# A change to a kernel

A Trainium2 kernel in raw Bass. Each change is traced through the code before it is run; then its result is given, and at the end why.

## The inputs

From the reference program:

~~~python
D_MODEL = 2048
BATCH = 1
SEQ = 256
DEPTH = 1
HEAD_DIM = 128
N_ATT_HEADS = 8
N_KV_GROUPS = 2
HEADS_PER_GROUP = N_ATT_HEADS // N_KV_GROUPS
ATT_WIDTH = N_ATT_HEADS * HEAD_DIM
KV_WIDTH = N_KV_GROUPS * HEAD_DIM
N_CONV_GROUPS = 8
CONV_WIDTH = N_CONV_GROUPS * HEAD_DIM
MIX_WIDTH = ATT_WIDTH + CONV_WIDTH
N_MIX_GROUPS = N_ATT_HEADS + N_CONV_GROUPS
N_BRANCH = 3
CMP_BLOCK = 32
CMP_STRIDE = 16
CMP_HIDDEN = 512
SLC_BLOCK = 64
N_SELECT = 16
WINDOW = 512
Q_BLOCK = 128
CONV_K = 3
PEER_HEADS = 8
N_KEYS = 128
N_EXPERTS = N_KEYS * N_KEYS
PEER_QDIM = 256
PEER_HALF = PEER_QDIM // 2
PEER_TOPK = 16
TOKEN_CHUNK = 128
ALPHA = (2.0 * DEPTH) ** 0.25
BETA = (8.0 * DEPTH) ** -0.25
LN_EPS = 1e-5
RMS_EPS = 1e-6
NEG_INF = -1e30
FORCE_BONUS = 1e4
SPLIT_SIZES = (ATT_WIDTH, KV_WIDTH, KV_WIDTH, KV_WIDTH, KV_WIDTH, KV_WIDTH, KV_WIDTH,
               N_ATT_HEADS * N_BRANCH, CONV_WIDTH, CONV_WIDTH, CONV_WIDTH)
IN_WIDTH = sum(SPLIT_SIZES)
def setup_inputs(seed: int = 0) -> dict:
    key = jax.random.key(seed)
    ks = jax.random.split(key, 24)
    L, D = DEPTH, D_MODEL
    nrm = lambda k, shape, sc: jax.random.normal(k, shape, jnp.float32) * sc
    col_scale = np.concatenate([
        np.ones(ATT_WIDTH), np.ones(KV_WIDTH), np.full(KV_WIDTH, BETA), np.ones(KV_WIDTH),
        np.full(KV_WIDTH, BETA), np.ones(KV_WIDTH), np.full(KV_WIDTH, BETA),
        np.ones(N_ATT_HEADS * N_BRANCH), np.full(CONV_WIDTH, BETA), np.ones(CONV_WIDTH),
        np.ones(CONV_WIDTH)]).astype(np.float32)
    return {
        'x': nrm(ks[0], (BATCH, SEQ, D), 1.0),
        'w_in': nrm(ks[1], (L, D, IN_WIDTH), D ** -0.5) * jnp.asarray(col_scale),
        'cmp_k_pos': nrm(ks[2], (L, CMP_BLOCK, HEAD_DIM), 0.1),
        'cmp_k_w1': nrm(ks[3], (L, CMP_BLOCK * HEAD_DIM, CMP_HIDDEN), (CMP_BLOCK * HEAD_DIM) ** -0.5),
        'cmp_k_b1': nrm(ks[4], (L, CMP_HIDDEN), 0.01),
        'cmp_k_w2': nrm(ks[5], (L, CMP_HIDDEN, HEAD_DIM), CMP_HIDDEN ** -0.5),
        'cmp_v_pos': nrm(ks[6], (L, CMP_BLOCK, HEAD_DIM), 0.1),
        'cmp_v_w1': nrm(ks[7], (L, CMP_BLOCK * HEAD_DIM, CMP_HIDDEN), (CMP_BLOCK * HEAD_DIM) ** -0.5),
        'cmp_v_b1': nrm(ks[8], (L, CMP_HIDDEN), 0.01),
        'cmp_v_w2': nrm(ks[9], (L, CMP_HIDDEN, HEAD_DIM), CMP_HIDDEN ** -0.5),
        'conv_w': nrm(ks[10], (L, CONV_K, CONV_WIDTH), 0.5),
        'head_norm_g': 1.0 + nrm(ks[11], (L, MIX_WIDTH), 0.02),
        'w_out': nrm(ks[12], (L, MIX_WIDTH, D), BETA * MIX_WIDTH ** -0.5),
        'ln1_g': 1.0 + nrm(ks[13], (L, D), 0.02),
        'ln1_b': nrm(ks[14], (L, D), 0.01),
        'w_query': nrm(ks[15], (L, D, PEER_HEADS * PEER_QDIM), D ** -0.5),
        'sub_keys': nrm(ks[16], (L, PEER_HEADS, 2, N_KEYS, PEER_HALF), PEER_HALF ** -0.5),
        'expert_u': nrm(ks[17], (L, N_EXPERTS, D), D ** -0.5),
        'expert_v': nrm(ks[18], (L, N_EXPERTS, D), BETA),
        'ln2_g': 1.0 + nrm(ks[19], (L, D), 0.02),
        'ln2_b': nrm(ks[20], (L, D), 0.01),
    }
def setup_inputs(seed=0):
    import zlib
    import numpy as np
    out = dict(_drawn_inputs(seed))
    spreads = {}
    factors = {'cmp_k_pos': 3.051, 'cmp_k_b1': 31.207, 'cmp_v_b1': 2.96, 'ln2_g': 8.508, 'ln2_b': 16.746}
    for name, (base, spread) in spreads.items():
        noise = np.random.default_rng([zlib.crc32(name.encode()), seed]).standard_normal(out[name].shape)
        drawn = base * np.exp(spread * noise) if base else spread * noise
        out[name] = __import__('jax').numpy.asarray(drawn.astype(out[name].dtype))
    for name, factor in factors.items():
        out[name] = (out[name] * factor).astype(out[name].dtype)
    return out
~~~

## The kernel

This version passes the check below. Parts that the changes do not touch are left out, as marked.

~~~python
import concourse.bass as bass
from concourse import mybir
F32 = mybir.dt.float32
F32R = mybir.dt.float32r
BF16 = mybir.dt.bfloat16
U32 = mybir.dt.uint32
ALU = mybir.AluOpType
ACT = mybir.ActivationFunctionType
AX = mybir.AxisListType
P = 128
D = 2048
SEQ = 256
KC = D // P
HD = 128
NH, NG = 8, 2
# ... lines 16 to 23 left out
NCMP = (SEQ - 32) // 16 + 1
# ... lines 25 to 29 left out
HALF = ET // 2
ALPHA = 2.0 ** 0.25
# ... lines 32 to 36 left out
S_KV = 0
# ... lines 38 to 40 left out
S_OUT = S_GRP + NG * GRP_SLOTS
S_Q = S_OUT + 64
S_U = S_Q + 64
S_V = S_U + 4 * ET
def build(nc, x, w_in, cmp_k_pos, cmp_k_w1, cmp_k_b1, cmp_k_w2, cmp_v_pos, cmp_v_w1, cmp_v_b1, cmp_v_w2,
# ... lines 46 to 48 left out
    out_v = out[0].rearrange("(t p) d -> p t d", p=P)
# ... lines 50 to 67 left out
    K = 1024
    o_act = top[0]
    act_hi = at("act_hi", [P, KC, SEQ], F32R)
    act_lo = at("act_lo", [P, KC, SEQ], F32R)
# ... lines 72 to 77 left out
    coef = at("coef", [P, ET, SEQ], F32)
    oc = o_ring + 16 * K
    end_coef = oc + 128 * K
    xh = at("xh", [P, 2, D], F32, oc + 16 * K)
    mix_hi = at("mix_hi", [P, KC, SEQ], F32R, oc + 32 * K)
    mix_lo = at("mix_lo", [P, KC, SEQ], F32R, oc + 48 * K)
    pos = [oc + 64 * K]
    def tmp(name, shape, dt=F32):
        n = 4
        for s in shape[1:]:
            n *= s
        t = at(name, shape, dt, pos[0])
        pos[0] += (n + 31) // 32 * 32
        assert pos[0] <= oc + 112 * K, name
        return t
    kT = tmp("kT", [P, 2, SEQ])
    v_sb = tmp("v_sb", [P, 2, 2, HD])
    o_qT = pos[0]
    qT = tmp("qT", [P, R, SEQ])
# ... lines 97 to 106 left out
    cu = tmp("cu", [P, 2, SEQ + 2])
# ... lines 108 to 120 left out
    norm_g = tmp("norm_g", [P, 2, 4])
    kc_g = tmp("kc_g", [P, 16])
    vc_g = tmp("vc_g", [16, HD])
    ones = tmp("ones", [P, P])
    onerow = tmp("onerow", [1, 32])
# ... lines 126 to 132 stand in the diff
    c_sb = tmp("c_sb", [P, 2, SEQ])
    cv = tmp("cv", [P, 2, SEQ])
    y_sb = tmp("y_sb", [P, 8, SEQ])
    sq = tmp("sq", [P, 8, SEQ])
    assert pos[0] <= oc + 116 * K
# ... lines 138 to 147 left out
    ln_g = at("ln_g", [P, D], F32, oc + 112 * K)
    ln_b = at("ln_b", [P, D], F32, oc + 120 * K)
    skeys = at("skeys", [P, 16, P], F32, oc + 32 * K)
    skT = at("skT", [P, 16, P], F32, oc + 40 * K)
    qp = at("qp", [P, 2, 2, SEQ], F32, oc + 48 * K)
# ... lines 153 to 176 left out
    g_rest = rtmp("g_rest", [P, SEQ])
# ... lines 178 to 180 left out
    res = at("res", [P, 2, D], F32, o_act)
    c_hi = at("c_hi", [P, 4, SEQ], F32R, o_act + 16 * K)
    c_lo = at("c_lo", [P, 4, SEQ], F32R, o_act + 20 * K)
    l2st = at("l2st", [P, 2, 4, 6], F32, o_act + 24 * K)
    l2mv = at("l2mv", [P, 2, 2], F32, o_act + 25 * K)
    l2rs = at("l2rs", [P, 2], F32, o_act + 25 * K + 64)
    eps2 = at("eps2", [P, 1], F32, o_act + 25 * K + 128)
    ln2g_sb = at("ln2g_sb", [P, D], F32, oc)
    ln2b_sb = at("ln2b_sb", [P, D], F32, oc + 8 * K)
    ident = at("ident", [P, P], F32)
# ... lines 191 to 197 left out
    bank = [nc.alloc_psum_tensor(f"bank{i}", [P, 512], F32) for i in range(8)]
# ... lines 199 to 207 left out
    S = {n: nc.alloc_semaphore(n) for n in names}
    s_w = [nc.alloc_semaphore(f"s_w{i}") for i in range(4)]
    s_x = [nc.alloc_semaphore(f"s_x{i}") for i in range(4)]
# ... lines 211 to 213 left out
    def bview(i, *shape):
        n = 1
        for s in shape:
            n *= s
        names_ = "abc"[:len(shape)]
        if len(shape) == 1:
            return bank[i][:, 0:n]
        return bank[i][:, 0:n].rearrange("p (%s) -> p %s" % (" ".join(names_), " ".join(names_)),
                                         **dict(zip(names_, shape)))
# ... lines 223 to 225 left out
    def _(sp):
        for q in range(4):
            sp.dma_start(xh[:, :, 512 * q:512 * q + 512], x_v[:, :, 512 * q:512 * q + 512]).then_inc(s_x[q], 16)
        def load_w(c, src, after):
            if after is not None:
                sp.wait_ge(S["lo_done"], after)
# ... lines 232 to 237 left out
        with sp.Fori(0, NG) as g:
            for t in range(10):
                for hh in range(2):
                    c = 2 * t + hh
                    after = S_GRP + GRP_SLOTS * g + 4 * (c - 3) if c >= 4 else 4 + 4 * c + (S_GRP + GRP_SLOTS - 16) * g
                    if t < 2:
                        sp.wait_ge(S["lo_done"], after)
                        for b in range(2):
                            src = kv_v[t, bass.ds(g, 1), b].rearrange("g p k c -> p k (g c)")
                            sp.dma_start(w_ring[:, c % 4, :, 128 * b:128 * b + 128],
                                         src[:, 8 * hh:8 * hh + 8, :]).then_inc(s_w[c % 4], 16)
                        continue
                    col = (0, 256, C0, U0, B0, C0 + 256, U0 + 256, B0 + 256)[t - 2] + 512 * g
                    load_w(c, win_v[:, 8 * hh:8 * hh + 8, bass.ds(col, 256)], after)
        for s0, view in ((S_OUT, wout_v), (S_Q, wq_v)):
            with sp.Fori(0, 4) as j:
                for c in range(4):
                    t, hh = divmod(c, 2)
                    load_w(c, view[:, 8 * hh:8 * hh + 8, bass.ds(512 * j + 256 * t, 256)],
                           s0 + 16 * j + 4 * (c - 3))
        def load_u(t, r):
            sp.dma_start(u_ring[:, r, :], eu_v[bass.ds(t, 1)].rearrange("t p d -> p (t d)")).then_inc(s_u[r], 16)
        for r in range(2):
            sp.wait_ge(S["lo_done"], S_U - 8 + 4 * r)
            load_u(r, r)
        with sp.Fori(1, ET // 2) as j:
            for r in range(2):
                sp.wait_ge(S["u_tr"], 8 * j + 4 * r - 4)
                load_u(2 * j + r, r)
        def load_v(ps, i, r):
            sp.dma_start(v_ring[:, r, :, :],
                         ev_v[bass.ds(32 * (ps // 2) + 2 * i + r, 1), ps % 2].rearrange("q p e d -> p (q e) d")
                         ).then_inc(s_v[r], 16)
        for r in range(2):
            sp.wait_ge(S["u_tr"], 4 * ET - 4 + 4 * r)
            load_v(0, 0, r)
        sp.wait_ge(S["slot_used"], S_V)
        sp.dma_start(res[:, :, :], h_v).then_inc(S["s_res"], 16)
        for ps in range(4):
            if ps == 3:
                sp.wait_ge(S["slot_used"], S_V + 2 * 128)
                for row, src in ((ln2g_sb, ln2_g), (ln2b_sb, ln2_b)):
                    sp.dma_start(row[:, :], src.partition_broadcast(P).rearrange("p a d -> p (a d)")
                                 ).then_inc(S["s_ln2row"], 16)
            with sp.Fori(1 if ps == 0 else 0, 16) as i:
# ... lines 283 to 292 stand in the diff
        pool.drain()
        nc.gpsimd.affine_select(out=ident[:, :], in_=ident[:, :], compare_op=ALU.not_equal, fill=1.0,
                                base=0, pattern=[[-1, P]], channel_multiplier=1).then_inc(S["s_ident"], 1)
        for c in range(4):
            pool.dma_start(w1_ring[:, c, :, :], w1_v[0][:, 4 * c:4 * c + 4, :]).then_inc(s_w1[c], 16)
# ... lines 298 to 313 left out
        nc.gpsimd.tensor_scalar(distc[:, :, :], distc[:, :, :], -15.5, None, ALU.add)
# ... lines 315 to 326 left out
            pool.wait_ge(S["lo_done"], S_CMP + 4 * (i - 3))
            pool.dma_start(w1_ring[:, i % 4, :, :], w1_v[i // 8][:, 4 * (i % 8):4 * (i % 8) + 4, :]
                           ).then_inc(s_w1[i % 4], 16)
        pool.wait_ge(S["lo_done"], S_CMP + 64)
        pool.dma_start(ln_g[:, :], ln1_g.partition_broadcast(P).rearrange("p a d -> p (a d)")).then_inc(S["s_lnrow"], 16)
# ... lines 332 to 338 stand in the diff
            pool.wait_ge(S["equal_ready"], n + 1)
            gate = tok_g[:, :, bass.ds(4 * n - 256 * half, 4)].unsqueeze(3).to_broadcast([P, 3, 4, HALF])
            nc.gpsimd.tensor_tensor(hotA[:, b, :, :, :], oneA[:, b, :, :].unsqueeze(1).to_broadcast([P, 3, 4, HALF]),
                                    gate, ALU.mult).then_inc(S["hot_ready"], 1)
        for half in range(2):
            with pool.Fori(0, 32) as j:
# ... lines 345 to 347 left out
    def _(pe):
        def tile(kind, acc, s, lo=0, hi=8):
            for c in range(lo, hi):
                pe.wait_ge(S["lo_done"], s + c + 1)
                r = c % 4
                for kk in range(2):
                    k = 2 * c + kk
                    for b in range(2):
                        o = bank[acc][:, 256 * b:256 * b + 256]
                        half = slice(128 * b, 128 * b + 128)
                        if kind == "T":
                            w = slice(256 * kk + 128 * b, 256 * kk + 128 * b + 128)
                            pairs = ((w_hi[:, r, w], act_hi[:, k, :]), (w_hi[:, r, w], act_lo[:, k, :]),
                                     (w_lo[:, r, w], act_hi[:, k, :]))
                        else:
                            a_hi, a_lo = (act_hi, act_lo) if kind == "V" else (mix_hi, mix_lo)
                            w = slice(256 * kk, 256 * kk + 256)
                            pairs = ((a_hi[:, k, half], w_hi[:, r, w]), (a_hi[:, k, half], w_lo[:, r, w]),
                                     (a_lo[:, k, half], w_hi[:, r, w]))
                        for n, (st, mv) in enumerate(pairs):
# ... lines 368 to 395 stand in the diff
            for k in range(KC):
                o = bank[3][:, 32 * t:32 * t + 24]
                nc.tensor.matmul(o, act_hi[:, k, tk], gw_hi[:, k, :], start=(k == 0), stop=False)
                nc.tensor.matmul(o, act_hi[:, k, tk], gw_lo[:, k, :], start=False, stop=False)
                ins = nc.tensor.matmul(o, act_lo[:, k, tk], gw_hi[:, k, :], start=False, stop=(k == KC - 1))
        ins.then_inc(S["gate_mm"], 1)
# ... lines 402 to 416 left out
        for kv in range(2):
            for m in range(4):
                o = bank[5][:, 128 * kv + 32 * m:128 * kv + 32 * m + 30]
                ins = nc.tensor.transpose(o, hid[0:30, kv, 128 * m:128 * m + 128], ident[0:30, 0:30])
        ins.then_inc(S["hidT_mm"], 1)
# ... lines 422 to 425 left out
        for g in range(NG):
            for m in range(4):
                ins = nc.tensor.matmul(bank[7][0:NCMP, 128 * g:128 * g + 128], hidT[:, 1, m, 15 * g:15 * g + 15],
                                       w2[:, 1, m, :], start=(m == 0), stop=(m == 3))
        ins.then_inc(S["cmp_mm"], 1)
        pe.wait_ge(S["cmp_ok"], 1)
        pe.wait_ge(S["gate_sig"], 1)
        with pe.Fori(0, NG) as g:
            s = S_GRP + GRP_SLOTS * g
            def score(r):
# ... lines 436 to 441 left out
                for t in range(2):
                    ins = nc.tensor.matmul(bank[3][:, 256 + 16 * t:272 + 16 * t], qT[:, r, 128 * t:128 * t + 128],
                                           kc_g[:, :], start=True, stop=True)
                ins.then_inc(S["qk_done"], 1)
            def transpose_probs(r):
# ... lines 447 to 453 left out
                for t in range(2):
                    ins = nc.tensor.transpose(bank[5][0:16, 256 + 128 * t:384 + 128 * t], scc[:, t, :], ident[:, :])
                ins.then_inc(S["pt_done"], 1)
            def attend(r):
# ... lines 458 to 465 left out
                for t, parts in ((0, parts0), (1, parts1)):
                    for n, (vv, pp) in enumerate(parts):
                        ins = nc.tensor.matmul(bank[6][:, 128 * t:128 * t + 128], vv, pp,
                                               start=(n == 0), stop=(n == len(parts) - 1))
                ins.then_inc(S["o_done"], 1)
            pe.wait_ge(S["acc_dve"], 4 * g + 1)
            tile("T", 0, s)
            pe.wait_ge(S["acc_dve"], 4 * g + 2)
            tile("V", 1, s + 8)
            pe.wait_ge(S["acc_act"], 6 * g + 1)
            tile("T", 0, s + 16)
            pe.wait_ge(S["acc_act"], 6 * g + 2)
            tile("T", 1, s + 24)
            pe.wait_ge(S["acc_act"], 6 * g + 3)
            pe.wait_ge(S["grp_ready"], g + 1)
            score(0)
            tile("T", 0, s + 32)
            transpose_probs(0)
            score(1)
            pe.wait_ge(S["acc_act"], 6 * g + 4)
            tile("T", 1, s + 40)
# ... lines 487 to 489 left out
            pe.wait_ge(S["acc_act"], 6 * g + 5)
            tile("T", 0, s + 48)
# ... lines 492 to 494 left out
            pe.wait_ge(S["acc_dve"], 4 * g + 3)
            tile("T", 1, s + 56)
            attend(2)
            transpose_probs(3)
            pe.wait_ge(S["acc_dve"], 4 * g + 4)
            tile("T", 0, s + 64)
            attend(3)
            pe.wait_ge(S["acc_act"], 6 * g + 6)
            tile("T", 1, s + 72, 0, 4)
# ... lines 504 to 510 left out
            tile("T", 1, s + 72, 4, 8)
            mean_square(3)
        pe.wait_ge(S["mix_ready"], 2 * NG - 1)
        with pe.Fori(0, 4) as j:
            for t in range(2):
                pe.wait_ge(S["acc_dve"], 1 + 4 * NG + 2 * j + t)
                tile("M", t, S_OUT + 16 * j + 8 * t, 0, 7)
                pe.wait_ge(S["mix_ready"], 2 * NG)
                tile("M", t, S_OUT + 16 * j + 8 * t, 7, 8)
        pe.wait_ge(S["s_skeys"], 16)
        for n in range(4):
            if n >= 2:
                pe.wait_ge(S["sk_ok"], n - 1)
# ... lines 524 to 534 stand in the diff
                for c in range(2):
                    ins = nc.tensor.matmul(bank[2 + b][:, 256 * t + 128 * c:256 * t + 128 * c + 128],
                                           qp[:, b, c, 128 * t:128 * t + 128],
# ... lines 538 to 552 stand in the diff
            for i in range(4):
                col = 512 * k + 128 * i
                ins = nc.tensor.transpose(bank[4 + k][:, 128 * i:128 * i + 128],
                                          u_ring[:, slot, col:col + 128], ident[:, :])
            ins.then_inc(S["u_tr"], 1)
        def gate_tokens(n, b, q0, q1):
# ... lines 559 to 562 left out
            for q in range(q0, q1):
                for part in range(3):
                    ins = nc.tensor.matmul(bank[2 + b][:, HALF * q:HALF * q + HALF], oneB[:, b, q, :],
                                           hotA[:, b, part, q, :], start=(part == 0), stop=(part == 2))
            if q1 == 4:
                ins.then_inc(S["hot_used"], 1)
        def u_body(i, gated, last):
            for c in range(16):
                tt, k = divmod(c, 4)
                if not (last and c >= 13):
# ... lines 573 to 575 left out
                if k == 0 and not (isinstance(i, int) and 4 * i + tt < 2):
                    pe.wait_ge(S["gelu_done"], 4 * i + tt - 1)
                for n in range(4):
                    dk = 4 * k + n
                    o = bank[tt % 2][:, 0:SEQ]
                    wh, wl = w_hi[:, k, 128 * n:128 * n + 128], w_lo[:, k, 128 * n:128 * n + 128]
                    nc.tensor.matmul(o, wh, act_hi[:, dk, :], start=(dk == 0), stop=False)
                    nc.tensor.matmul(o, wh, act_lo[:, dk, :], start=False, stop=False)
                    ins = nc.tensor.matmul(o, wl, act_hi[:, dk, :], start=False, stop=(dk == KC - 1))
                ins.then_inc(S["slot_used"], 1)
                if gated and c % 4 < 2:
# ... lines 587 to 592 stand in the diff
        pe.wait_ge(S["picks_ok"], 1)
        for n in range(6):
            a, t = divmod(n, 2)
            ins = nc.tensor.transpose(bank[2 + n // 4][:, 128 * (n % 4):128 * (n % 4) + 128],
                                      picks_t[:, a, t, :, :].rearrange("p h k -> p (h k)"), ident[:, :])
        ins.then_inc(S["tok_mm"], 1)
        pe.wait_ge(S["tok_ok"], 1)
        u_body(16, True, False)
        with pe.Fori(17, 31) as i:
            u_body(i, True, False)
        u_body(31, True, True)
        def v_body(ps, i, first, last):
            b0 = (4, 4, 0, 4)[ps]
            for c in range(8):
                tt, jc = divmod(c, 2)
                r = c % 4
                pe.wait_ge(S["lo_done"], S_V + 128 * ps + 8 * i + c + 1)
                if jc == 0:
                    pe.wait_ge(S["c_lo_ok"], 64 * ps + 4 * i + tt + 1)
                for t in range(2):
                    o = bank[b0 + 2 * t + jc][:, :]
                    tk = slice(128 * t, 128 * t + 128)
                    nc.tensor.matmul(o, c_hi[:, tt, tk], w_hi[:, r, :], start=first and tt == 0, stop=False)
                    nc.tensor.matmul(o, c_hi[:, tt, tk], w_lo[:, r, :], start=False, stop=False)
                    ins = nc.tensor.matmul(o, c_lo[:, tt, tk], w_hi[:, r, :], start=False,
                                           stop=last and tt == 3)
                ins.then_inc(S["slot_used"], 1)
# ... lines 620 to 623 left out
        for ps in range(4):
# ... lines 625 to 629 left out
            with pe.Fori(1, 15) as i:
# ... lines 631 to 633 left out
    def _(act):
# ... lines 635 to 648 left out
        def hi_w(s, c, n):
            for q in range(c, c + n):
                if q % 4 == 0:
                    act.wait_ge(s_w[(q // 4) % 4], s_count(s, q))
                if not (isinstance(s, int) and s + q < 4):
                    act.wait_ge(S["slot_used"], s + q - 3)
                src = w_ring[:, (q // 4) % 4, 2 * (q % 4):2 * (q % 4) + 2, :].rearrange("p k c -> p (k c)")
                nc.scalar.activation(w_hi[:, q % 4, :], src, ACT.Copy).then_inc(S["hi_done"], 1)
        def s_count(s, q):
# ... lines 658 to 670 stand in the diff
        for kv in range(2):
            act.wait_ge(S["blk_raw"], kv + 1)
            nc.scalar.activation(blk_hi[:, kv, :, :], blk[:, :, :], ACT.Copy).then_inc(S["blk_hi_ok"], 1)
        def hi_cmp(q0, q1):
            for q in range(q0, q1):
# ... lines 676 to 678 left out
                nc.scalar.activation(w_hi[:, q % 4, :], w1_ring[:, (q // 4) % 4, q % 4, :], ACT.Copy
# ... lines 680 to 691 left out
        hi_w(S_GRP, 0, 4)
        hidden(1)
        with act.Fori(0, NG) as g:
            s = S_GRP + GRP_SLOTS * g
            def expo(r, c):
# ... lines 697 to 700 left out
                hi_w(s, c, 1)
# ... lines 702 to 704 left out
                hi_w(s, c + 1, 1)
                for t in range(2):
                    ins = nc.scalar.activation(scc[:, t, 0:NCMP], scc[:, t, 0:NCMP], ACT.Exp,
                                               bias=nmx[:, 4 + t:5 + t], accum_out=sums[:, 4 + t:5 + t])
                ins.then_inc(S["exps"], 1)
                hi_w(s, c + 2, 1)
            def probs_out(r):
                act.wait_ge(S["pt_done"], R * g + r + 1)
                nc.scalar.activation(pT1[:, :, :, :].rearrange("p b c t -> p (b c t)"), bank[4][:, :], ACT.Copy
                                     ).then_inc(S["pt_act"], 1)
            def att_out(r):
                act.wait_ge(S["o_done"], R * g + r + 1)
                nc.scalar.activation(y_sb[:, r, :], bank[6][:, 0:SEQ], ACT.Copy).then_inc(S["y_att"], 1)
            def tile_out(dst, src, end, scale=1.0):
                act.wait_ge(S["slot_used"], s + end)
                nc.scalar.activation(dst, src, ACT.Copy, scale=scale).then_inc(S["acc_act"], 1)
# ... lines 721 to 741 left out
            hi_w(s, 63, 5)
            tile_out(c_sb[:, :, :], bview(1, 2, SEQ), 64)
            att_out(2)
            probs_out(3)
            hi_w(s, 68, 8)
# ... lines 747 to 751 left out
            def inverse_rms(n0, n1):
                for n in range(n0, n1):
                    act.wait_ge(S["norm_mm"], 4 * g + n + 1)
                    nc.scalar.activation(sq[:, 2 * n:2 * n + 2, :], bview(2 + n, 2, SEQ), ACT.Ln, bias=eps[:, 0:1])
                act.drain()
                for n in range(n0, n1):
                    nc.scalar.activation(sq[:, 2 * n:2 * n + 2, :], sq[:, 2 * n:2 * n + 2, :], ACT.Exp, scale=-0.5
                                         ).then_inc(S["rms_ok"], 1)
            def mix_part(k, n0, n1):
                act.wait_ge(S["mixf_ready"], 2 * g + k + 1)
                if n0 == 0:
                    nc.scalar.activation(mix_hi[:, bass.ds(R * g, R), :], y_sb[:, 0:4, :], ACT.Copy)
                    n0 = 2
                w = 2 * (n1 - n0)
                nc.scalar.activation(mix_hi[:, bass.ds(R * g + NH + 2 * n0 - 4, w), :],
                                     y_sb[:, 2 * n0:2 * n1, :], ACT.Copy).then_inc(S["mix_hi_ok"], 1)
# ... lines 768 to 771 left out
            hi_w(s, 76, 3)
            inverse_rms(0, 3)
            hi_w(s, 79, 2)
            mix_part(0, 0, 3)
            hi_w(s, 81, 3)
# ... lines 777 to 780 left out
        with act.Fori(0, 4) as j:
            hi_w(S_OUT + 16 * j, 4, 16)
        act.wait_ge(S["var_ok"], 1)
        nc.scalar.activation(lnrs[:, :], lnmv[:, :, 1], ACT.Sqrt, bias=eps[:, 1:2]).then_inc(S["std_ok"], 1)
        for n in range(4):
# ... lines 786 to 792 stand in the diff
        def score_out(h, b):
# ... lines 794 to 810 stand in the diff
            act.wait_ge(S["u_tr"], 16 * i + c + 1)
            act.wait_ge(S["slot_used"], S_U + 16 * i + c - 3)
            nc.scalar.activation(w_hi[:, c % 4, :], bank[4 + c % 4][:, :], ACT.Copy).then_inc(S["hi_done"], 1)
        def u_body(i, last):
            for tt in range(4):
                for c in range(4 * tt + 3, 4 * tt + 7):
                    if not (last and c >= 16):
                        hi_u(i, c)
                act.wait_ge(S["slot_used"], S_U + 16 * i + 4 * tt + 4)
                nc.scalar.activation(coef[:, bass.ds(4 * i + tt, 1), :].rearrange("p a t -> p (a t)"),
                                     bank[tt % 2][:, 0:SEQ], ACT.Gelu_apprx_tanh).then_inc(S["gelu_done"], 1)
# ... lines 822 to 827 stand in the diff
        nc.scalar.activation(picks[:, 2, :, :], picks[:, 2, :, :], ACT.Exp).then_inc(S["picks_exp"], 1)
        with act.Fori(16, 31) as i:
            u_body(i, False)
        u_body(31, True)
        def hi_v(ps, i, c):
# ... lines 833 to 835 left out
            tt, jc = divmod(c, 2)
            nc.scalar.activation(w_hi[:, c % 4, :], v_ring[:, tt // 2, tt % 2, 512 * jc:512 * jc + 512],
                                 ACT.Copy).then_inc(S["hi_done"], 1)
        def hi_c(ps, i, tt):
            m = 64 * ps + 4 * i + tt
            if not (isinstance(m, int) and m < 4):
                act.wait_ge(S["slot_used"], S_V + 2 * m - 6)
            nc.scalar.activation(c_hi[:, tt, :],
                                 coef[:, bass.ds(64 * (ps // 2) + 4 * i + tt, 1), :].rearrange("p a t -> p (a t)"),
                                 ACT.Copy).then_inc(S["c_hi_ok"], 1)
        def v_body(ps, i):
            for tt in range(4):
                first = tt == 0 and isinstance(i, int)
                if not first:
                    hi_c(ps, i, tt)
                for jc in range(2):
                    hi_v(ps, i, 2 * tt + jc)
                if first:
                    act.wait_ge(S["g_mul"], 64 * (ps // 2 + 1))
                    hi_c(ps, i, tt)
        for ps in range(4):
            v_body(ps, 0)
            with act.Fori(1, 16) as i:
                v_body(ps, i)
        act.wait_ge(S["var2_ok"], 1)
        nc.scalar.activation(l2rs[:, :], l2mv[:, :, 1], ACT.Sqrt, bias=eps2[:, 0:1]).then_inc(S["std2_ok"], 1)
    @block.vector
    def _(dve):
        V = nc.vector
        def lo_w(s, c, n):
            for q in range(c, c + n):
                dve.wait_ge(S["hi_done"], s + q + 1)
# ... lines 868 to 880 stand in the diff
        V.tensor_tensor(gw_lo[:, :, :], gw[:, :, :], gw_hi[:, :, :].bitcast(F32), ALU.subtract
                        ).then_inc(S["gw_ready"], 1)
        dve.drain()
        def blocks(kv):
            dve.wait_ge(S["slot_used"], S_KV + 8 * (kv + 1))
            for g in range(NG):
                for hh in range(2):
                    src = bank[kv][:, 256 * g + 16 * hh:256 * g + 16 * hh + 240].rearrange("p (n s) -> p s n", s=16)
                    add = params[:, 40 + 32 * kv + 16 * hh:56 + 32 * kv + 16 * hh].unsqueeze(2).to_broadcast([P, 16, NCMP])
                    V.tensor_tensor(blk[:, 16 * hh:16 * hh + 16, 15 * g:15 * g + 15], src, add, ALU.add)
            dve.drain().then_inc(S["blk_raw"], 1)
            dve.drain().then_inc(S["acc_dve"], 1)
        def blocks_lo(kv):
            dve.wait_ge(S["blk_hi_ok"], kv + 1)
            V.tensor_tensor(blk_lo[:, kv, :, :], blk[:, :, :], blk_hi[:, kv, :, :].bitcast(F32), ALU.subtract
                            ).then_inc(S["blk_ready"], 1)
            dve.drain()
        def lo_cmp(q0, q1):
            for q in range(q0, q1):
                dve.wait_ge(S["hi_done"], S_CMP + q + 1)
                V.tensor_tensor(w_lo[:, q % 4, :], w1_ring[:, (q // 4) % 4, q % 4, :],
                                w_hi[:, q % 4, :].bitcast(F32), ALU.subtract).then_inc(S["lo_done"], 1)
        lo_w(S_KV, 8, 4)
        blocks(0)
        lo_w(S_KV, 12, 4)
# ... lines 906 to 913 left out
        lo_w(S_GRP, 0, 4)
# ... lines 915 to 922 left out
        with dve.Fori(0, NG) as g:
# ... lines 924 to 926 left out
            V.tensor_copy(nslope_g[:, :], nslope[:, bass.ds(R * g, R)])
# ... lines 928 to 931 left out
            V.tensor_copy(vc_g[0:NCMP, :], squeeze1(vc_all[0:NCMP, bass.ds(g, 1), :])).then_inc(S["grp_ready"], 1)
            def bias(r):
# ... lines 934 to 947 left out
                V.tensor_scalar(nmx[:, :], mx[:, :], -1.0, None, ALU.mult).then_inc(S["biased"], 1)
# ... lines 949 to 965 left out
            def conv_in(b, end):
                dve.wait_ge(S["slot_used"], s + end)
                dve.wait_ge(S["acc_act"], 6 * g + 5 + (b == 0))
                V.tensor_tensor(cu[:, :, 2:SEQ + 2], bview(b, 2, SEQ), c_sb[:, :, :], ALU.mult
                                ).then_inc(S["acc_dve"], 1)
# ... lines 971 to 979 left out
            def conv_out(pair, b, end):
                dve.wait_ge(S["slot_used"], s + end)
                V.tensor_tensor(y_sb[:, 4 + 2 * pair:6 + 2 * pair, :], bview(b, 2, SEQ), cv[:, :, :], ALU.mult)
                dve.drain().then_inc(S["acc_dve"], 1)
# ... lines 984 to 1005 left out
            lo_w(s, 61, 1)
            conv_tap(0, 1)
            lo_w(s, 62, 1)
            scale(3)
            lo_w(s, 63, 1)
            conv_tap(0, 2)
            conv_out(0, 0, 56)
            lo_w(s, 64, 4)
            probs_out(3)
            lo_w(s, 68, 8)
            conv_in(0, 72)
            lo_w(s, 76, 1)
            conv_tap(1, 0)
            lo_w(s, 77, 1)
            conv_tap(1, 1)
            conv_tap(1, 2)
            lo_w(s, 78, 1)
            def normed(k, n0, n1):
                for n in range(n0, n1):
                    dve.wait_ge(S["rms_ok"], 4 * g + n + 1)
                    for b in range(2 * n, 2 * n + 2):
                        ins = V.scalar_tensor_tensor(y_sb[:, b, :], y_sb[:, b, :], norm_g[:, b // 4, b % 4:b % 4 + 1],
                                                     sq[:, b, :], ALU.mult, ALU.mult)
                ins.then_inc(S["mixf_ready"], 1)
            def mix_part(k, n0, n1):
                dve.wait_ge(S["mix_hi_ok"], 2 * g + k + 1)
                if n0 == 0:
                    V.tensor_tensor(mix_lo[:, bass.ds(R * g, R), :], y_sb[:, 0:4, :],
                                    mix_hi[:, bass.ds(R * g, R), :].bitcast(F32), ALU.subtract)
                    n0 = 2
                w = 2 * (n1 - n0)
                blocks_ = bass.ds(R * g + NH + 2 * n0 - 4, w)
                V.tensor_tensor(mix_lo[:, blocks_, :], y_sb[:, 2 * n0:2 * n1, :],
                                mix_hi[:, blocks_, :].bitcast(F32), ALU.subtract).then_inc(S["mix_ready"], 1)
            normed(0, 0, 3)
            lo_w(s, 79, 2)
            mix_part(0, 0, 3)
            lo_w(s, 81, 3)
# ... lines 1044 to 1046 left out
        with dve.Fori(0, 4) as j:
            s = S_OUT + 16 * j
            for t in range(2):
                lo_w(s, 8 * t + 4, 8)
                dve.wait_ge(S["slot_used"], s + 8 * t + 8)
# ... lines 1052 to 1081 stand in the diff
            for q in range(c, c + n):
                dve.wait_ge(S["hi_done"], S_U + 16 * i + q + 1)
                V.tensor_tensor(w_lo[:, q % 4, :], bank[4 + q % 4][:, :], w_hi[:, q % 4, :].bitcast(F32),
                                ALU.subtract).then_inc(S["lo_done"], 1)
        def top16(val, idx, src, other):
# ... lines 1087 to 1094 left out
        dve.wait_ge(S["score_ok"], 8)
        V.tensor_copy(iota16[:, :], iota[:, 0:16])
        with dve.Fori(0, 16) as i:
            lo_u(i, 0, 2)
            V.tensor_copy(rs[:, :, :], scores[:, bass.ds(i, 1), :, :].rearrange("p a c n -> p (a c) n"))
# ... lines 1100 to 1107 left out
            V.tensor_tensor(cand[:, :, :], t_val[:, 0, :].unsqueeze(2).to_broadcast([P, 16, 16]),
                            t_val[:, 1, :].unsqueeze(1).to_broadcast([P, 16, 16]), ALU.add)
# ... lines 1110 to 1148 left out
        V.tensor_tensor(picks[:, 2, :, :], picks[:, 2, :, :], psum_k[:, :].unsqueeze(2).to_broadcast([P, 16, TOPK]),
                        ALU.subtract).then_inc(S["picks_raw"], 1)
# ... lines 1151 to 1163 left out
        V.tensor_copy(g_rest[:, :], bank[3][:, 0:SEQ]).then_inc(S["tok_ok"], 1)
# ... lines 1165 to 1171 left out
        def equal(n, b, half):
            if not (isinstance(n, int) and n < 2):
                dve.wait_ge(S["hot_used"], n - 1)
            tok = bass.ds(4 * n - 256 * half, 4)
# ... lines 1176 to 1181 left out
        def gate_mul(n, b, half):
            dve.wait_ge(S["hot_used"], n + 1)
            view = coef[:, HALF * half:HALF * half + HALF, bass.ds(4 * n - 256 * half, 4)].rearrange("p k t -> p t k")
            V.tensor_tensor(view, view, bview(2 + b, 4, HALF), ALU.mult).then_inc(S["g_mul"], 1)
        dve.wait_ge(S["gelu_done"], HALF)
        def u_gated(i, done, last):
            n = 4 * i - 64
            for c in range(16):
                if c >= done:
                    lo_u(i, c, 1)
                if c % 4 == 2 and not (last and c == 14):
# ... lines 1193 to 1198 left out
        with dve.Fori(17, 31) as i:
            u_gated(i, 0, False)
        u_gated(31, 0, True)
        def lo_c(ps, i, tt):
            dve.wait_ge(S["c_hi_ok"], 64 * ps + 4 * i + tt + 1)
            tile_c = coef[:, bass.ds(64 * (ps // 2) + 4 * i + tt, 1), :].rearrange("p a t -> p (a t)")
            V.tensor_tensor(c_lo[:, tt, :], tile_c, c_hi[:, tt, :].bitcast(F32), ALU.subtract
                            ).then_inc(S["c_lo_ok"], 1)
        def v_body(ps, i):
            n = 64 + 32 * ps + 2 * i
            for c in range(8):
                tt, jc = divmod(c, 2)
                if jc == 0 and not (c == 0 and isinstance(i, int)):
                    lo_c(ps, i, tt)
                dve.wait_ge(S["hi_done"], S_V + 128 * ps + 8 * i + c + 1)
                V.tensor_tensor(w_lo[:, c % 4, :], v_ring[:, tt // 2, tt % 2, 512 * jc:512 * jc + 512],
                                w_hi[:, c % 4, :].bitcast(F32), ALU.subtract).then_inc(S["lo_done"], 1)
                if c == 1 and isinstance(i, int):
                    lo_c(ps, i, 0)
                if ps < 2 and c in (1, 5) and not (ps == 1 and isinstance(i, int) and i == 15 and c == 5):
                    equal(n + c // 4 + 1, (c // 4 + 1) % 2, 1)
                if ps < 2 and c in (4, 7):
# ... lines 1221 to 1228 stand in the diff
                    if ps < 2:
                        ins = V.scalar_tensor_tensor(cols, cols, ALPHA, acc, ALU.mult, ALU.add)
# ... lines 1231 to 1236 stand in the diff
            v_body(0, i)
        dve.wait_ge(S["s_res"], 16)
        add_pass(0)
        for ps in range(1, 4):
# ... lines 1241 to 1246 stand in the diff
                v_body(ps, 0)
                with dve.Fori(1, 15) as i:
                    v_body(ps, i)
# ... lines 1250 to 1257 stand in the diff
        'expert_v', 'ln2_g', 'ln2_b']
def kernel(**inputs):
    import numpy as _np
    import concourse.bacc as _bacc
    from concourse import mybir as _mybir
# ... lines 1263 to 1269 left out
    out = nc.dram_tensor("out_0_dram", (1, SEQ, D), _mybir.dt.float32, kind="ExternalOutput").ap()
# ... lines 1271 to 1273 left out
~~~

## The check

Each version is built for the chip and then run in the instruction-level simulator with its race detector on. The run must end, and the outputs must be finite and agree with the reference within bounds. A version can fail by a data race, a semaphore race, a deadlock, NaN or inf, wrong values, a read of memory that it has not written, or a refusal by the build. The simulator fills memory that was never written with NaN and refuses most reads of bytes that still belong to an earlier tile. The race detector takes semaphore waits and drains, with what follows from them, as order. Queue order serves between TensorE's matmuls and transposes, except in the row-tile case below; on another engine it does not order a compute instruction's write after an earlier compute instruction's read, whatever the distance. It also counts as data races, when nothing orders them, two engines on one PSUM bank and 32-partition quadrant, reads included; two matmuls from different row tiles of one tiling mode into one bank and quadrant; and two Pool instructions in which different Q7 cores both read or both write the same 16 partitions, the cores being counted from each operand's start partition. A wait on an engine's compute instruction covers its earlier compute instructions. Most reads of SBUF or PSUM bytes last written under another tensor's name are refused, padding included.

## Change 1, to the kernel above

~~~diff
--- before.py
+++ after.py
@@ -126,7 +126,7 @@
     eps = tmp("eps", [P, 2])
     b1row = tmp("b1row", [1, 2, CHID])
     gsig = tmp("gsig", [P, 2, 3 * NH])
-    lnst = tmp("lnst", [P, 2, 4, 6])
+    lnst = tmp("lnst", [P, 2, 8, 6])
     lnmv = tmp("lnmv", [P, 2, 2])
     lnrs = tmp("lnrs", [P, 2])
     assert pos[0] <= oc + 96 * K, pos[0] - oc
@@ -283,10 +283,10 @@
                 for r in range(2):
                     sp.wait_ge(S["lo_done"], S_V + 128 * ps + 8 * i + 4 * r - 4)
                     load_v(ps, i, r)
-        for t in range(2):
-            sp.wait_ge(S["final_ok"], t + 1)
-            sp.dma_start(out_v[:, t, :], res[:, t, :]).then_inc(S["s_out"], 16)
-        sp.wait_ge(S["s_out"], 32)
+        for q in range(4):
+            sp.wait_ge(S["final_ok"], q + 1)
+            sp.dma_start(out_v[:, :, 512 * q:512 * q + 512], res[:, :, 512 * q:512 * q + 512]).then_inc(S["s_out"], 16)
+        sp.wait_ge(S["s_out"], 64)
     @block.gpsimd
     def _(pool):
         nc.gpsimd.memset(ident[:, :], 0.0)
@@ -332,7 +332,7 @@
         pool.dma_start(ln_b[:, :], ln1_b.partition_broadcast(P).rearrange("p a d -> p (a d)")).then_inc(S["s_lnrow"], 16)
         pool.wait_ge(S["slot_used"], S_Q)
         pool.dma_start(skeys[:, :, :], sub_keys[0].rearrange("h c n d -> n (h c) d")).then_inc(S["s_skeys"], 16)
-        pool.wait_ge(S["ln1_done"], 2)
+        pool.wait_ge(S["ln1_done"], 4)
         pool.dma_start(h_v, xh[:, :, :]).then_inc(S["s_hspill"], 16)
         pool.wait_ge(S["s_hspill"], 16)
         def weigh(half, n, b):
@@ -368,28 +368,32 @@
                             ins = nc.tensor.matmul(o, st, mv, start=(k == 0 and b == 0 and n == 0),
                                                    stop=(k == KC - 1 and n == 2), skip_group_check=True)
                 ins.then_inc(S["slot_used"], 1)
-        def transpose_act(n0):
-            for u in range(8):
-                n = n0 + u
-                if u % 2 == 0 and n0 == 0:
-                    pe.wait_ge(s_x[u // 2], 16)
-                if u % 2 == 0 and n0:
-                    pe.wait_ge(S["ln1_done"], 2)
-                if n >= 4:
-                    pe.wait_ge(S["tr_lo"], n - 3)
-                for kk in range(2):
-                    for t in range(2):
-                        col = 128 * (2 * u + kk)
-                        ins = nc.tensor.transpose(bank[4 + u % 4][:, 256 * kk + 128 * t:256 * kk + 128 * t + 128],
-                                                  xh[:, t, col:col + 128], ident[:, :])
-                ins.then_inc(S["tr_done"], 1)
+        def transpose_unit(n0, u):
+            if u % 2 == 0 and n0 == 0:
+                pe.wait_ge(s_x[u // 2], 16)
+            if u % 2 == 0 and n0:
+                pe.wait_ge(S["ln1_done"], u // 2 + 1)
+            if n0 + u >= 4:
+                pe.wait_ge(S["tr_lo"], n0 + u - 3)
+            for kk in range(2):
+                for t in range(2):
+                    col = 128 * (2 * u + kk)
+                    ins = nc.tensor.transpose(bank[4 + u % 4][:, 256 * kk + 128 * t:256 * kk + 128 * t + 128],
+                                              xh[:, t, col:col + 128], ident[:, :])
+            ins.then_inc(S["tr_done"], 1)
+        def first_tile(n0, s):
+            transpose_unit(n0, 0)
+            transpose_unit(n0, 1)
+            for c in range(8):
+                if c + 2 < 8:
+                    transpose_unit(n0, c + 2)
+                pe.wait_ge(S["tr_lo"], n0 + c + 1)
+                tile("T", 0, s, c, c + 1)
         pe.wait_ge(S["s_ident"], 1)
-        transpose_act(0)
+        first_tile(0, S_KV)
         pe.wait_ge(S["s_small"], 16 * 7)
         nc.tensor.transpose(bank[2][:, 0:104], prow[0:104, :], ident[0:104, 0:104]).then_inc(S["params_T"], 1)
-        pe.wait_ge(S["tr_lo"], 8)
-        for t in range(2):
-            tile("T", t, S_KV + 8 * t)
+        tile("T", 1, S_KV + 8)
         pe.wait_ge(S["gw_ready"], 1)
         for t in range(2):
             tk = slice(128 * t, 128 * t + 128)
@@ -524,11 +528,9 @@
             for i in range(4):
                 ins = nc.tensor.transpose(bank[2 + n % 2][:, 128 * i:128 * i + 128], skeys[:, 4 * n + i, :], ident[:, :])
             ins.then_inc(S["sk_mm"], 1)
-        pe.wait_ge(S["ln1_done"], 2)
-        transpose_act(8)
-        pe.wait_ge(S["tr_lo"], 16)
+        pe.wait_ge(S["acc_dve"], 2 + 4 * NG + 8)
+        first_tile(8, S_Q)
         pe.wait_ge(S["sk_ok"], 4)
-        pe.wait_ge(S["acc_dve"], 2 + 4 * NG + 8)
         def scores_of(h, b):
             pe.wait_ge(S["acc_act"], 6 * NG + h + 1)
             for t in range(2):
@@ -538,15 +540,17 @@
                                            skT[:, bass.ds(2 * h + c, 1), :].rearrange("p a n -> p (a n)"),
                                            start=True, stop=True)
             ins.then_inc(S["score_mm"], 1)
-        with pe.Fori(0, 4) as j:
-            s = S_Q + 16 * j
-            pe.wait_ge(S["acc_act"], 6 * NG + 2 * j)
-            tile("T", 0, s)
-            tile("T", 1, s + 8, 0, 4)
+        def odd_tile(j):
+            tile("T", 1, S_Q + 16 * j + 8, 0, 4)
             scores_of(2 * j, 0)
-            tile("T", 1, s + 8, 4, 8)
-            scores_of(2 * j + 1, 1)
-        pe.wait_ge(S["score_ok"], 8)
+            tile("T", 1, S_Q + 16 * j + 8, 4, 8)
+        odd_tile(0)
+        with pe.Fori(1, 4) as j:
+            pe.wait_ge(S["acc_act"], 6 * NG + 2 * j - 1)
+            tile("T", 0, S_Q + 16 * j, 0, 2)
+            scores_of(2 * j - 1, 1)
+            tile("T", 0, S_Q + 16 * j, 2, 8)
+            odd_tile(j)
         def transpose_u(count, k, slot):
             if k == 0:
                 pe.wait_ge(s_u[slot], count)
@@ -587,6 +591,8 @@
                     gate_tokens(4 * i - 64 + c // 4, (c // 4) % 2, 2 * (c % 4), 2 * (c % 4) + 2)
         for k in range(3):
             transpose_u(16, k, 0)
+        scores_of(7, 1)
+        pe.wait_ge(S["score_ok"], 8)
         u_body(0, False, False)
         with pe.Fori(1, 16) as i:
             u_body(i, False, False)
@@ -658,13 +664,15 @@
             if s is S_KV:
                 return 32
             return 2 * (s - 64) + (q // 16 + 1) * 32
-        def transpose_hi(n0):
-            for u in range(8):
-                act.wait_ge(S["tr_done"], n0 + u + 1)
-                nc.scalar.activation(act_hi[:, 2 * u:2 * u + 2, :], bview(4 + u % 4, 2, SEQ), ACT.Copy
-                                     ).then_inc(S["tr_hi"], 1)
-        transpose_hi(0)
-        hi_w(S_KV, 0, 8)
+        def transpose_hi(n0, u):
+            act.wait_ge(S["tr_done"], n0 + u + 1)
+            nc.scalar.activation(act_hi[:, 2 * u:2 * u + 2, :], bview(4 + u % 4, 2, SEQ), ACT.Copy
+                                 ).then_inc(S["tr_hi"], 1)
+        for u in range(8):
+            transpose_hi(0, u)
+            if u >= 3:
+                hi_w(S_KV, u - 3, 1)
+        hi_w(S_KV, 5, 3)
         act.wait_ge(S["s_small"], 16 * 7)
         nc.scalar.activation(gw_hi[:, :, :], gw[:, :, :], ACT.Copy).then_inc(S["gw_hi_ok"], 1)
         hi_w(S_KV, 8, 8)
@@ -786,7 +794,10 @@
             act.wait_ge(S["sk_mm"], n + 1)
             nc.scalar.activation(skT[:, 4 * n:4 * n + 4, :].rearrange("p a n -> p (a n)"), bank[2 + n % 2][:, :],
                                  ACT.Copy).then_inc(S["sk_ok"], 1)
-        transpose_hi(8)
+        for u in range(8):
+            transpose_hi(8, u)
+            if u >= 4:
+                hi_w(S_Q, u, 1)
         def head_out(h, b, slots):
             act.wait_ge(S["slot_used"], slots)
             nc.scalar.activation(qp[:, b, :, :], bview(b, 2, SEQ), ACT.Copy).then_inc(S["acc_act"], 1)
@@ -794,17 +805,21 @@
             act.wait_ge(S["score_mm"], h + 1)
             nc.scalar.activation(scores[:, bass.ds(2 * h, 2), :, :], bview(2 + b, 2, 2, NKEY), ACT.Copy
                                  ).then_inc(S["score_ok"], 1)
+        def q_rest(j, last):
+            s = S_Q + 16 * j
+            hi_w(s, 8, 4)
+            head_out(2 * j, 0, s + 8)
+            hi_w(s, 12, 3)
+            score_out(2 * j, 0)
+            hi_w(s, 15, 1 if last else 5)
+            head_out(2 * j + 1, 1, s + 16)
+        q_rest(0, False)
         def q_body(j, last):
-            s = S_Q + 16 * j
-            hi_w(s, 4, 8)
-            head_out(2 * j, 0, s + 8)
-            hi_w(s, 12, 4)
-            score_out(2 * j, 0)
-            if not last:
-                hi_w(s, 16, 4)
-            head_out(2 * j + 1, 1, s + 16)
-            score_out(2 * j + 1, 1)
-        with act.Fori(0, 3) as j:
+            hi_w(S_Q + 16 * j, 4, 2)
+            score_out(2 * j - 1, 1)
+            hi_w(S_Q + 16 * j, 6, 2)
+            q_rest(j, last)
+        with act.Fori(1, 3) as j:
             q_body(j, False)
         q_body(3, True)
         def hi_u(i, c):
@@ -822,6 +837,7 @@
         act.wait_ge(S["s_hspill"], 16)
         for c in range(3):
             hi_u(0, c)
+        score_out(7, 1)
         with act.Fori(0, 16) as i:
             u_body(i, False)
         act.wait_ge(S["picks_raw"], 1)
@@ -868,13 +884,15 @@
                 src = w_ring[:, (q // 4) % 4, 2 * (q % 4):2 * (q % 4) + 2, :].rearrange("p k c -> p (k c)")
                 V.tensor_tensor(w_lo[:, q % 4, :], src, w_hi[:, q % 4, :].bitcast(F32), ALU.subtract
                                 ).then_inc(S["lo_done"], 1)
-        def transpose_lo(n0):
-            for u in range(8):
-                dve.wait_ge(S["tr_hi"], n0 + u + 1)
-                V.tensor_tensor(act_lo[:, 2 * u:2 * u + 2, :], bview(4 + u % 4, 2, SEQ),
-                                act_hi[:, 2 * u:2 * u + 2, :].bitcast(F32), ALU.subtract).then_inc(S["tr_lo"], 1)
-        transpose_lo(0)
-        lo_w(S_KV, 0, 8)
+        def transpose_lo(n0, u):
+            dve.wait_ge(S["tr_hi"], n0 + u + 1)
+            V.tensor_tensor(act_lo[:, 2 * u:2 * u + 2, :], bview(4 + u % 4, 2, SEQ),
+                            act_hi[:, 2 * u:2 * u + 2, :].bitcast(F32), ALU.subtract).then_inc(S["tr_lo"], 1)
+        for u in range(8):
+            transpose_lo(0, u)
+            if u >= 3:
+                lo_w(S_KV, u - 3, 1)
+        lo_w(S_KV, 5, 3)
         dve.wait_ge(S["params_T"], 1)
         V.tensor_copy(params[:, :], bank[2][:, 0:104]).then_inc(S["params_ok"], 1)
         dve.wait_ge(S["gw_hi_ok"], 1)
@@ -1052,30 +1070,40 @@
                 cols = xh[:, :, bass.ds(512 * j + 256 * t, 256)]
                 V.scalar_tensor_tensor(cols, cols, ALPHA, bview(t, 2, 256), ALU.mult, ALU.add
                                        ).then_inc(S["acc_dve"], 1)
-        def layer_norm(buf, st, mv, rs_, done_var, done_std, ready, g_row, b_row, row_sem, n_rows):
-            dve.drain()
-            for t in range(2):
-                for q in range(4):
-                    V.bn_stats(st[:, t, q, :], buf[:, t, 512 * q:512 * q + 512])
+                dve.drain()
+                for tt in range(2):
+                    V.bn_stats(lnst[:, tt, bass.ds(2 * j + t, 1), :].rearrange("p a s -> p (a s)"),
+                               xh[:, tt, bass.ds(512 * j + 256 * t, 256)])
+        def mean_rstd(st, mv, rs_, done_var, done_std):
             dve.drain()
             for t in range(2):
                 V.bn_aggr(mv[:, t, :], st[:, t, :, :])
             dve.drain().then_inc(done_var, 1)
             dve.wait_ge(done_std, 1)
             V.reciprocal(rs_[:, :], rs_[:, :])
-            dve.wait_ge(row_sem, n_rows)
-            dve.drain()
+            dve.drain()
+        def norm_cols(buf, mv, rs_, g_row, b_row, q, ready):
+            cols = slice(512 * q, 512 * q + 512)
             for t in range(2):
-                V.tensor_scalar(buf[:, t, :], buf[:, t, :], mv[:, t, 0:1], rs_[:, t:t + 1], ALU.subtract, ALU.mult)
+                V.scalar_tensor_tensor(buf[:, t, cols], buf[:, t, cols], mv[:, t, 0:1], g_row[:, cols],
+                                       ALU.subtract, ALU.mult)
             dve.drain()
             for t in range(2):
-                V.tensor_tensor(buf[:, t, :], buf[:, t, :], g_row[:, :], ALU.mult)
-            dve.drain()
-            for t in range(2):
-                V.tensor_tensor(buf[:, t, :], buf[:, t, :], b_row[:, :], ALU.add).then_inc(ready, 1)
-        layer_norm(xh, lnst, lnmv, lnrs, S["var_ok"], S["std_ok"], S["ln1_done"], ln_g, ln_b, S["s_lnrow"], 32)
-        transpose_lo(8)
-        with dve.Fori(0, 3) as j:
+                ins = V.scalar_tensor_tensor(buf[:, t, cols], buf[:, t, cols], rs_[:, t:t + 1], b_row[:, cols],
+                                             ALU.mult, ALU.add)
+            ins.then_inc(ready, 1)
+        mean_rstd(lnst, lnmv, lnrs, S["var_ok"], S["std_ok"])
+        dve.wait_ge(S["s_lnrow"], 32)
+        norm_cols(xh, lnmv, lnrs, ln_g, ln_b, 0, S["ln1_done"])
+        norm_cols(xh, lnmv, lnrs, ln_g, ln_b, 1, S["ln1_done"])
+        for u in range(8):
+            transpose_lo(8, u)
+            if u >= 4:
+                lo_w(S_Q, u, 1)
+            if u in (1, 3):
+                norm_cols(xh, lnmv, lnrs, ln_g, ln_b, 2 + u // 2, S["ln1_done"])
+        lo_w(S_Q, 8, 12)
+        with dve.Fori(1, 3) as j:
             lo_w(S_Q + 16 * j, 4, 16)
         lo_w(S_Q + 48, 4, 12)
         def lo_u(i, c, n):
@@ -1221,8 +1249,8 @@
                     gate_mul(n + c // 7, c // 7, 1)
         def add_pass(ps):
             dve.wait_ge(S["slot_used"], S_V + 128 * (ps + 1))
-            for t in range(2):
-                for jc in range(2):
+            for jc in range(2):
+                for t in range(2):
                     col = 1024 * (ps % 2) + 512 * jc
                     cols = res[:, t, col:col + 512]
                     acc = bank[(4, 4, 0, 4)[ps] + 2 * t + jc][:, :]
@@ -1231,6 +1259,9 @@
                     else:
                         ins = V.tensor_tensor(cols, cols, acc, ALU.add)
             ins.then_inc(S["pass_read"], 1)
+        def stats(q):
+            for t in range(2):
+                V.bn_stats(l2st[:, t, q, :], res[:, t, 512 * q:512 * q + 512])
         equal(64, 0, 1)
         v_body(0, 0)
         with dve.Fori(1, 16) as i:
@@ -1241,6 +1272,10 @@
             if ps > 1:
                 v_body(ps, 0)
                 add_pass(ps - 1)
+                if ps == 3:
+                    dve.drain()
+                    stats(0)
+                    stats(1)
                 with dve.Fori(1, 16) as i:
                     v_body(ps, i)
             else:
@@ -1250,8 +1285,13 @@
                 v_body(ps, 15)
         V.memset(eps2[:, :], LN_EPS)
         add_pass(3)
-        layer_norm(res, l2st, l2mv, l2rs, S["var2_ok"], S["std2_ok"], S["final_ok"], ln2g_sb, ln2b_sb,
-                   S["s_ln2row"], 32)
+        dve.drain()
+        stats(2)
+        stats(3)
+        mean_rstd(l2st, l2mv, l2rs, S["var2_ok"], S["std2_ok"])
+        dve.wait_ge(S["s_ln2row"], 32)
+        for q in range(4):
+            norm_cols(res, l2mv, l2rs, ln2g_sb, ln2b_sb, q, S["final_ok"])
     block_cm.__exit__(None, None, None)
 _INS = ['x', 'w_in', 'cmp_k_pos', 'cmp_k_w1', 'cmp_k_b1', 'cmp_k_w2', 'cmp_v_pos', 'cmp_v_w1', 'cmp_v_b1',
         'cmp_v_w2', 'conv_w', 'head_norm_g', 'w_out', 'ln1_g', 'ln1_b', 'w_query', 'sub_keys', 'expert_u',
~~~

### Trace

1. Hunks in order.
 - `lnst` grows from `[P, 2, 4, 6]` to `[P, 2, 8, 6]`.
 - SP stores the output as four column quarters, with `final_ok` 1 to 4 and `s_out` 64.
 - Pool spills after `ln1_done` 4.
 - PE: `transpose_act` becomes `transpose_unit` plus `first_tile`, interleaving transposes (banks 4 to 7) with the first "T" tile (bank 0). Semaphores: `tr_done`, `tr_lo`, `lo_done`, `slot_used`.
 - PE before the queries: wait on `acc_dve` 18, then `first_tile(8, S_Q)`. The query loop is peeled and odd heads' scores move later; `scores_of(7, 1)` goes after three `transpose_u` calls.
 - ACT: `transpose_hi(n0, u)` is interleaved with `hi_w`, for S_KV and for S_Q; the query loop is re-cut; `score_out(7, 1)` moves.
 - DVE: `transpose_lo(n0, u)` is interleaved with `lo_w`; bn_stats move into the output loop; layer norm is split into `mean_rstd` and `norm_cols`; `add_pass` loops are swapped; `stats` is added.

2. `lnst`: 2·8·6·4 = 384 bytes against 192 before, so `pos` grows by 192 bytes. The total depends on allocations left out, and the growth is small, so no sum is formed. The writer is the new `V.bn_stats(lnst[:, tt, bass.ds(2 * j + t, 1), :]...)`: index 2j+t runs 0, 1, ..., 7 and covers all eight slots before `bn_aggr` reads them after a drain. Closed.

3. First interleave on PE, `first_tile(0, S_KV)` with S_KV = 0. It calls `transpose_unit(0, 0)` and `transpose_unit(0, 1)`. At c = 0 it calls `transpose_unit(0, 2)`, since 0+2 < 8. For these units the waits are `s_x[0]` and `s_x[1]`, which the SP loads meet; `n0 + u >= 4` is false, so no `tr_lo` wait is met. After the three units `tr_done` reaches 3. PE then runs `pe.wait_ge(S["tr_lo"], 1)` and `tile("T", 0, 0, 0, 1)`, whose first instruction is `pe.wait_ge(S["lo_done"], s + c + 1)`, that is `lo_done` ≥ 1. Unit 3 comes only at c = 1, after this tile's matmuls.

4. Who raises `lo_done` to 1? On DVE the loop is `for u in range(8): transpose_lo(0, u)`, followed by `if u >= 3: lo_w(S_KV, u - 3, 1)`. So slot 0 is made at u = 3, after `transpose_lo(0, 3)`, which starts with `dve.wait_ge(S["tr_hi"], n0 + u + 1)`, here `tr_hi` ≥ 4. Also `lo_w` needs `hi_done` ≥ 1.

5. Who raises `tr_hi` to 4 and `hi_done` to 1? On ACT the loop is the same: `transpose_hi(0, u)`, then `hi_w(S_KV, u - 3, 1)` from u = 3. Units 0, 1 and 2 pass on `tr_done` 1, 2 and 3, giving `tr_hi` = 3. At u = 3 ACT meets `act.wait_ge(S["tr_done"], 4)`, and the first `hi_w` stands behind it in the same queue.

6. Question: does anything let PE issue unit 3 before tile 0? PE's instructions are one program and the wait on `lo_done` stands ahead of unit 3. State: `tr_done` = 3, `tr_hi` = 3, `tr_lo` = 3, `hi_done` = 0, `lo_done` = 0. PE waits for `lo_done` ≥ 1, ACT for `tr_done` ≥ 4, DVE for `tr_hi` ≥ 4. The three waits form a ring: unit 3 is behind tile 0, tile 0 is behind `lo_w` slot 0, and slot 0 is behind unit 3.

7. Could another increment break the ring? `lo_done` counts slots, and slot 0 of S_KV is the first: the old code made it by `lo_w(S_KV, 0, 8)` at the same place, and the old `tile` waited on the same count s + c + 1. The old ACT and DVE waited for the same `tr_done` and `tr_hi` counts, n0 + u + 1, which unit increments alone fit. Lines before this loop on ACT are left out in part, but an earlier increment there would make the old counts run one ahead of their data. SP and Pool do not raise `tr_done` in the printed code. The ring holds on every schedule. In the old code all eight units were issued before the first tile, so the ring did not exist.

8. Second interleave, `first_tile(8, S_Q)`, for contrast. Slots S_Q + 0 to 3 are made by the output loop: `lo_w(s, 8 * t + 4, 8)` at j = 3, t = 1 covers S_OUT + 60 to 67, and S_Q is S_OUT + 64. Tiles c = 0 to 3 therefore need no slot from this loop. Slot u ≥ 4 follows unit u, and unit u is issued at c = u − 2, two tiles ahead of tile u. For u = 4, `hi_w` waits for `slot_used` S_Q + 1, tile 0, which precedes unit 4. `ln1_done` 3 is met after `transpose_lo(8, 1)`, which needs only units 0 and 1; `ln1_done` 4 follows `transpose_lo(8, 3)`, with unit 3 issued at c = 1. No ring here.

9. Activation bytes in that tile: tile c reads `act_hi[:, k, :]` for k = 2c and 2c+1, written by unit c, and PE waits `tr_lo` ≥ n0 + c + 1. Each unit's bank is reused only after `tr_lo` n0 + u − 3. Closed.

10. `acc_dve` 18: two from `blocks`, eight from two groups, eight from the output loop, so bank 0 is evacuated before the query tile writes it. Closed.

11. `norm_cols` computes (x − mean)·g, drains, then multiplies by rs and adds b. This equals the old formula, and quarters are disjoint. `mean_rstd` drains after the reciprocal, which orders the pointer scalar; the Trainium skill on the Vector engine says a same-engine read after write is not safe without such an order. `ln1_done` and `final_ok` now reach 4, matching Pool and SP; `s_out` 4·16 = 64. Closed.

12. Late scores: `scores_of(7, 1)` waits for `acc_act` 6·NG + 8, and `head_out(7)` precedes ACT's `hi_u(0, 0)`. ACT runs three `hi_u`, which need `u_tr` 1 to 3 from the three `transpose_u` calls ahead of `scores_of`; then `score_out(7, 1)` follows. No ring.

13. Ranking: the only fault found is the ring of steps 3 to 7, in the very first tile, before any output and certain on every schedule. Forecast: the run stops with PE, ACT and DVE waiting on each other.

Verdict before the run: it deadlocks (chance of passing: 2 in 100).

### Result

The version deadlocked.

~~~text
DeadlockException: Deadlock detected!
simulate(): machine quiescent with 58 timeline(s) still parked — deadlock:
  core 0 I-10671: parked on SemWait { wait: SyncWait { sync_type: semaphore, id: 130, ant_name: Some("lo_done"), wait_mode: sem_ge_reg, wait_value: None, wait_reg: Some("SP_tmp_175") }, receive_overhead_ns: 0 }
  core 0 I-6517: parked on SemWait { wait: SyncWait { sync_type: semaphore, id: 110, ant_name: Some("tr_done"), wait_mode: sem_ge_imm, wait_value: Some(4), wait_reg: None }, receive_overhead_ns: 8 }
  core 0 I-787: parked on SemWait { wait: SyncWait { sync_type: semaphore, id: 130, ant_name: Some("lo_done"), wait_mode: sem_ge_imm, wait_value: Some(20), wait_reg: None }, receive_overhead_ns: 8 }
  core 0 I-8453: parked on SemWait { wait: SyncWait { sync_type: semaphore, id: 111, ant_name: Some("tr_hi"), wait_mode: sem_ge_imm, wait_value: Some(4), wait_reg: None }, receive_overhead_ns: 7 }
[cut]
~~~

## Trying a fix

Step 6 found this ring: `tr_done` ≥ 4 is ACT's line and `tr_hi` ≥ 4 is DVE's. PE's line falls in the cut part. Slot c must follow unit c + 2, the newest issued before tile c, in both loops; `first_tile` stays for S_Q.

~~~diff
--- before.py
+++ after.py
@@ -671,7 +671,7 @@
         for u in range(8):
             transpose_hi(0, u)
-            if u >= 3:
-                hi_w(S_KV, u - 3, 1)
-        hi_w(S_KV, 5, 3)
+            if u >= 2:
+                hi_w(S_KV, u - 2, 1)
+        hi_w(S_KV, 6, 2)
         act.wait_ge(S["s_small"], 16 * 7)
         nc.scalar.activation(gw_hi[:, :, :], gw[:, :, :], ACT.Copy).then_inc(S["gw_hi_ok"], 1)
@@ -891,7 +891,7 @@
         for u in range(8):
             transpose_lo(0, u)
-            if u >= 3:
-                lo_w(S_KV, u - 3, 1)
-        lo_w(S_KV, 5, 3)
+            if u >= 2:
+                lo_w(S_KV, u - 2, 1)
+        lo_w(S_KV, 6, 2)
         dve.wait_ge(S["params_T"], 1)
         V.tensor_copy(params[:, :], bank[2][:, 0:104]).then_inc(S["params_ok"], 1)
~~~

Units 0 to 2 now suffice for slot 0, so tile 0 runs and unit 3 follows. Slots 0 to 5 follow units 2 to 7, and slots 6 and 7 come last, still eight in all. Slot 4 waits for `slot_used` 1, and tile 0 precedes unit 6. No space changes. The remaining risk is a second fault, hidden so far, in the query loop, the late scores or the split layer norm; their printed counts agree. Chance of passing: 86 in 100.

The patched version passed the check.

The run bears out the forecast: the ring is gone, and the query loop, late scores and split layer norm passed too; the patched version was not run on a chip. The patch cures the fault and gives up no part of the change, since only the place of the S_KV slots among the units on ACT and DVE moves. The words "must follow unit c + 2" above are stricter than needed: a slot may stand earlier where its `slot_used` wait allows, but behind no unit later than c + 2. Issuing unit c + 3 ahead of tile c in `first_tile` would be another place to mend, untested.

## Why change 1 failed

An in-order engine that makes what another waits for must not put it behind a wait that ends, directly or through a third engine, only on something the waiting engine issues afterwards. The rule follows from program order on PE, ACT and DVE: a parked wait holds everything behind it. Before the change all eight units were issued before the first tile, so none stood behind a `lo_done` wait.

A chip would hang too (not run): the code's waits form the ring, and the Trainium skill's page on debugging hangs lists an unsatisfiable set of semaphore waits as a cause.

The trace in hindsight. The forecast was right, and steps 3 to 6 decided it. Step 7 met lines left out on ACT and argued from the old counts; the result settles that doubt, since nothing unseen broke the ring. The contrast in step 8 holds up: for S_Q, slots 0 to 3 come from the output loop, and slot 4 follows unit 4, issued at c = 2. The patched version leaves those lines as they were.

To carry over. When a change interleaves a producer's units with a consumer across in-order engines, count how many units the first engine issues before each of its waits on the others, and check that the others make the awaited slot behind no later unit.
